# A change to a kernel

A Trainium2 kernel in Tile for eight cores. Each change is traced through the code before it is run; then its result is given, and at the end why.

## The inputs

From the reference program:

~~~python
D_MODEL = 2048
BATCH = 1
SEQ = 512
DEPTH = 1
GRID_W = 64
CTX_LEN = 256
HEAD_DIM = 128
GDN_HEADS = 8
ATTN_HEADS = 8
KV_HEADS = 2
GQA_GROUP = ATTN_HEADS // KV_HEADS
GDN_WIDTH = GDN_HEADS * HEAD_DIM
ATTN_WIDTH = ATTN_HEADS * HEAD_DIM
KV_WIDTH = KV_HEADS * HEAD_DIM
MIX_WIDTH = GDN_WIDTH + ATTN_WIDTH
IN_COLS = 3 * GDN_WIDTH + GDN_WIDTH + 4 * GDN_HEADS + ATTN_WIDTH + 2 * KV_WIDTH + ATTN_WIDTH
CONV_K = 5
CHUNK = 64
Q_BLOCK = 128
ROPE_THETA = 10000.0
ROPE_HALF = HEAD_DIM // 4
EPS = 1e-6
kernel_name = 'hymba_style_gdn_gqa_diffusion_block'
_drawn_inputs = setup_float32
def setup_float32(seed: int = 0) -> dict:
    key = jax.random.key(0)
    ks = jax.random.split(key, 16)
    nrm = jax.random.normal
    dt = jnp.exp(jax.random.uniform(ks[10], (DEPTH, 2, GDN_HEADS), minval=np.log(1e-3), maxval=np.log(1e-1)))
    return {
        'x': nrm(ks[0], (BATCH, SEQ, D_MODEL), jnp.float32),
        'c': nrm(ks[1], (BATCH, D_MODEL), jnp.float32),
        'ctx': nrm(ks[2], (BATCH, CTX_LEN, D_MODEL), jnp.float32),
        'c_ctx': nrm(ks[3], (D_MODEL,), jnp.float32),
        'w_ada': nrm(ks[4], (DEPTH, D_MODEL, 3 * D_MODEL), jnp.float32) * D_MODEL ** -0.5,
        'b_ada': nrm(ks[5], (DEPTH, 3 * D_MODEL), jnp.float32) * 0.02,
        'norm_w': 1.0 + 0.02 * nrm(ks[6], (DEPTH, D_MODEL), jnp.float32),
        'w_in': nrm(ks[7], (DEPTH, D_MODEL, IN_COLS), jnp.float32) * D_MODEL ** -0.5,
        'conv_w': nrm(ks[8], (DEPTH, CONV_K, 3 * GDN_WIDTH), jnp.float32) * CONV_K ** -0.5,
        'a_log': jnp.log(jax.random.uniform(ks[9], (DEPTH, 2, GDN_HEADS), minval=1.0, maxval=16.0)),
        'dt_bias': dt + jnp.log(-jnp.expm1(-dt)),
        'gdn_norm_w': 1.0 + 0.02 * nrm(ks[11], (DEPTH, HEAD_DIM), jnp.float32),
        'q_norm_w': 1.0 + 0.02 * nrm(ks[12], (DEPTH, HEAD_DIM), jnp.float32),
        'k_norm_w': 1.0 + 0.02 * nrm(ks[13], (DEPTH, HEAD_DIM), jnp.float32),
        'w_out': nrm(ks[14], (DEPTH, MIX_WIDTH, D_MODEL), jnp.float32) * MIX_WIDTH ** -0.5,
        'final_norm_w': 1.0 + 0.02 * nrm(ks[15], (D_MODEL,), jnp.float32),
    }
def setup_float32(seed=0):
    import zlib
    import numpy as np
    out = dict(_drawn_inputs(seed))
    spreads = {}
    factors = {'b_ada': 3.036,
     'norm_w': 6.168,
     'gdn_norm_w': 8.0,
     'q_norm_w': 8.0,
     'k_norm_w': 8.0,
     'final_norm_w': 2.754}
    for name, (base, spread) in spreads.items():
        noise = np.random.default_rng([zlib.crc32(name.encode()), seed]).standard_normal(out[name].shape)
        drawn = base * np.exp(spread * noise) if base else spread * noise
        out[name] = __import__('jax').numpy.asarray(drawn.astype(out[name].dtype))
    for name, factor in factors.items():
        out[name] = (out[name] * factor).astype(out[name].dtype)
    return out
def setup_inputs():
    return {k: jnp.asarray(v).astype(jnp.bfloat16) for k, v in setup_float32(0).items()}
~~~

## The kernel

This version passes the check below. Parts that the changes do not touch are left out, as marked.

~~~python
import numpy as np
import ml_dtypes
from concourse import mybir, bass
from concourse.libnrt import PhysicalAddress
from concourse.replica_groups import logical_to_physical_core_id
from concourse.kernels.custom_comms.operand import get_peer_info
BF = mybir.dt.bfloat16
F32 = mybir.dt.float32
AF = mybir.ActivationFunctionType
ALU = mybir.AluOpType
AX = mybir.AxisListType
G8 = [list(range(8))]
EPS = 1e-6
LEVELS = (2, 4, 8, 16, 32, 64)
def input_shard_spec():
    return {
        "w_out": (None, None, "hbm"),
        "final_norm_w": ("hbm",),
    }
def _consts():
    i = np.arange(128)
    ident = np.eye(128)
# ... lines 23 to 30 left out
        same = (i[:, None] // (2 * b)) == (i[None, :] // (2 * b))
# ... lines 32 to 34 left out
        ms.append(np.concatenate([mf, mf.T], axis=1))
# ... lines 36 to 45 left out
def kernel(tc, ins, outs):
# ... lines 47 to 51 left out
    kv_d = nc.dram_tensor("kv_all", [8, 128, 384], F32)
    x, ctx = ins["x"], ins["ctx"]
    w_in, w_ada, w_out = ins["w_in"], ins["w_ada"], ins["w_out"]
    PE, V, S, P, Y = nc.tensor, nc.vector, nc.scalar, nc.gpsimd, nc.sync
    ET = mybir.EngineType
# ... lines 57 to 59 left out
    sb = es.enter_context(tc.sbuf_pool(name="sb", bufs=1))
    wkp = es.enter_context(tc.sbuf_pool(name="wkp", bufs=2))
    ps = es.enter_context(tc.psum_pool(name="ps", bufs=1))
    def T(shape, dt, name, tag=None):
        return sb.tile(shape, dt, name=name, tag=tag or name)
    def acc(name="acc"):
        return ps.tile([128, 512], F32, name=name, tag="acc", bufs=3)
    def wps(name="w", dt=F32, shape=None):
        return ps.tile(shape or [128, 512], dt, name=name, tag="w", bufs=5)
    def mm(out, lhsT, rhs, start, stop, sk=True):
        return PE.matmul(out, lhsT=lhsT, rhs=rhs, start=start, stop=stop, skip_group_check=sk)
    def warm(n):
        wt = wps("warm")
        for _ in range(n):
            mm(wt[:], ident, wad[:, 0, :], True, True)
    def gather(dst, src, pat):
        with tc.collective(replica_groups=G8, shared_outs=[dst], sems=1) as cc:
            inc = cc.remote_dma_broadcast_einops(dst, src, remote_sem=cc.sems[0], repeat=pat)
            cc.wait_inc(cc.sems[0], inc, acquire=[dst])
            return cc.last_trigger
    ppid = nc.gpsimd.partition_id()
# ... lines 81 to 92 left out
    pid = nc.sync.partition_id()
# ... lines 94 to 101 left out
    wad = T([128, 16, 512], BF, "wad")
# ... lines 103 to 112 left out
    UU = (ca[:, 1, :], ca[:, 2, :])
    MB = (ca[:, 4, :], ca[:, 5, :])
    W = {}
    def wload(nm, off, col):
        W[nm] = T([128, 16, 128], BF, "w" + nm)
        return Y.dma_start(out=W[nm][:], in_=w_v[:, :, bass.ds(col * 128 + off, 128)])
# ... lines 119 to 126 left out
    def late(d, t):
        tc.add_manual_dep(d.ins, t.ins.name, mybir.DependencyInfo(mybir.DependencyClass.Sync, mybir.DependencyReason.DATA), reason="behind the exchange")
        return d
# ... lines 130 to 140 left out
    V.tensor_copy(out=ccol[:], in_=pt[:])
    ce = T([128, 32], F32, "ce")
    S.activation(out=ce[:], in_=ccol[:], func=AF.Exp, scale=-1.0)
    V.tensor_scalar(out=ce[:], in0=ce[:], scalar1=1.0, scalar2=None, op0=ALU.add)
    V.reciprocal(out=ce[:], in_=ce[:])
    V.tensor_tensor(out=ce[:], in0=ce[:], in1=ccol[:], op=ALU.mult)
    sc = T([128, 2, 32], BF, "sc")
    V.tensor_copy(out=sc[:, 0], in_=ce[:])
    V.tensor_tensor(out=sc[:, 1], in0=ce[:], in1=sc[:, 0], op=ALU.subtract)
# ... lines 150 to 152 left out
    S.activation(out=scr[:], in_=xs[:], func=AF.Square, accum_out=ssx[:])
    lnx = T([96, 1], F32, "lnx")
    S.activation(out=lnx[:], in_=ssx[:], func=AF.Ln, scale=1.0 / 2048, bias=epsc[0:96, :])
    rsx = T([96, 1], F32, "rsx")
    S.activation(out=rsx[:], in_=lnx[:], func=AF.Exp, scale=-0.5)
    xf = T([96, 2048], F32, "xf")
    for hf in range(2):
        V.tensor_scalar(out=xf[:, hf * 1024:(hf + 1) * 1024], in0=xs[:, hf * 1024:(hf + 1) * 1024], scalar1=rsx[:], scalar2=None, op0=ALU.mult)
# ... lines 161 to 172 left out
    V.tensor_copy(out=cols[:, 64:82], in_=ptb2[:])
    dg = T([128, 15, 128], BF, "dg")
    for n in range(15):
        S.activation(out=dg[:, n, :], in_=ident, func=AF.Copy, scale=cols[:, 67 + n:68 + n])
# ... lines 177 to 182 left out
    V.tensor_copy(out=cols[:, 0:64], in_=ptb[:])
    modm = T([128, 4, 2], F32, "modm")
    V.tensor_copy(out=modm[:], in_=pm[:, :, 0, :])
    V.tensor_tensor(out=modm[:], in0=modm[:], in1=pm[:, :, 1, :], op=ALU.add)
# ... lines 187 to 193 left out
        V.tensor_tensor(out=sh[:, v, :], in0=mod48[:, 0:16, v], in1=cols[:, 16:32], op=ALU.add)
        V.scalar_tensor_tensor(out=am[:, v, :], in0=mod48[:, 16:32, v], scalar=1.0, in1=cols[:, 32:48], op0=ALU.add, op1=ALU.add)
        V.tensor_tensor(out=am[:, v, :], in0=am[:, v, :], in1=cols[:, 0:16], op=ALU.mult)
# ... lines 197 to 209 left out
    S.activation(out=nea[:], in_=al16[0:96, 0:16], func=AF.Exp)
    gv = T([96, 32], F32, "gv")
    S.activation(out=gv[:, 0:16], in_=pg[:, 0:16], func=AF.Exp, scale=-1.0)
    gy = T([96, 16], F32, "gy")
    V.tensor_tensor(out=gy[:], in0=pg[:, 16:32], in1=al16[0:96, 16:32], op=ALU.add)
    V.tensor_scalar(out=gv[:, 0:16], in0=gv[:, 0:16], scalar1=1.0, scalar2=None, op0=ALU.add)
    ga = T([96, 16], F32, "ga")
    V.scalar_tensor_tensor(out=ga[:], in0=gy[:], scalar=-1.0, in1=gy[:], op0=ALU.mult, op1=ALU.max)
    ge = T([96, 16], F32, "ge")
    S.activation(out=ge[:], in_=ga[:], func=AF.Exp, scale=-1.0)
    S.activation(out=ge[:], in_=ge[:], func=AF.Ln, bias=1.0)
    V.reciprocal(out=gv[:, 0:16], in_=gv[:, 0:16])
    V.scalar_tensor_tensor(out=ge[:], in0=gy[:], scalar=0.0, in1=ge[:], op0=ALU.max, op1=ALU.add)
    V.scalar_tensor_tensor(out=gv[:, 16:32], in0=ge[:], scalar=-1.0, in1=nea[:], op0=ALU.mult, op1=ALU.mult)
    gp = T([96, 3, 32], BF, "gp")
    V.tensor_copy(out=gp[:, 0], in_=gv[:])
    V.tensor_tensor(out=gv[:], in0=gv[:], in1=gp[:, 0], op=ALU.subtract)
    V.tensor_copy(out=gp[:, 1], in_=gv[:])
    V.tensor_tensor(out=gp[:, 2], in0=gv[:], in1=gp[:, 1], op=ALU.subtract)
    gpa = T([96, 8, 3, 32], BF, "gpa")
    with tc.collective(replica_groups=G8, shared_outs=[every[0][:], every[1][:], gpa[:]], sems=3) as cc:
        for n in range(2):
            cc.remote_dma_broadcast_einops(every[n][:], mine[n][:], remote_sem=cc.sems[n], repeat="R p k t -> S p R k t")
        trg = cc.last_trigger
        cc.remote_dma_broadcast_einops(gpa[:], gp[:], remote_sem=cc.sems[2], repeat="R p s c -> S p R s c")
        cc.wait_inc(cc.sems[0], 16, acquire=[every[0][:]])
        cc.wait_inc(cc.sems[1], 16, acquire=[every[1][:]])
        cc.wait_inc(cc.sems[2], 16, acquire=[gpa[:]])
    late(Y.dma_start(out=W["v"][:, 8:16, :], in_=wv_src[:, 8:16, :]), trg)
    Y.dma_start(out=ca[:, 1:6, :], in_=ca_v[:, 1:6, :])
    wload("kv", 5152, pid // 2)
    wload("q", 0, pid)
    wload("z", 3072, pid)
    cm = T([128, 7, 2, 128], BF, "cm")
    Y.dma_start(out=cm[:], in_=cm_d[:, :].rearrange("p (l d c) -> p l d c", l=7, d=2))
    wload("za", 5664, pid)
    wload("qa", 4128, pid)
    rp = T([128, 2, 512], F32, "rp")
    Y.dma_start(out=rp[:], in_=rp_d[:, :].rearrange("p (l c) -> p l c", l=2))
    def pmm(a, w, k, sel, start, stop):
        e = every[k // 8]
        if sel == "ctx":
            rhs, o = e[:, :, k % 8, 64:96], a.rearrange("p (r t) -> p r t", r=8)
        elif sel == "lat":
            rhs, o = e[:, :, k % 8, 0:64], a.rearrange("p (r t) -> p r t", r=8)
        else:
            rhs, o = e[:, bass.ds((tpid % 2) * 4, 4), k % 8, :], a.rearrange("p (r t) -> p r t", r=4)
        mm(o, w[:, k, :], rhs, start, stop)
    akl, avl, actx = acc("akl"), acc("avl"), acc("actx")
    def kvp(nm, hf, part):
        al_, co = (akl, 0) if nm == "k" else (avl, 256)
        for k in range(8 * hf, 8 * hf + 8):
            if part == "ctx":
                pmm(actx[:, co:co + 256], W[nm], k, "ctx", k == 0 and nm == "k", k == 15)
            else:
                pmm(al_[:], W[nm], k, "lat", k == 0, k == 15)
    warm(6)
    for nm, hf in (("k", 0), ("v", 0), ("k", 1)):
        kvp(nm, hf, "ctx")
        kvp(nm, hf, "lat")
    wgt = T([128, 16, 256], BF, "wgt")
    xr = T([128, 1024], BF, "xr")
    fw = T([128, 1024], BF, "fw")
    wo = []
    wo_v = w_out[0].rearrange("(k p) c -> p k c", p=128)
    def late_loads():
        Y.dma_start(out=wgt[:], in_=wada_v[:, :, bass.ds(pid * 256 + 4096, 256)])
        Y.dma_start(out=xr[:], in_=x[0, bass.ds((pid // 2) * 128, 128), bass.ds((pid % 2) * 1024, 1024)])
        Y.dma_start(out=fw[:], in_=ins["final_norm_w"][:].partition_broadcast(128))
        wo_load((("wad", range(8, 16)),))
    parts = {}
    def wo_load(which):
        for tg, ks in which:
            t_ = T([128, len(ks), 1024], BF, "wo" + tg, tag=tg)
            for q in range(0, len(ks), 2):
                Y.dma_start(out=t_[:, q:q + 2, :], in_=wo_v[:, ks[0] + q:ks[0] + q + 2, :])
            for q, k in enumerate(ks):
                parts[k] = t_[:, q, :]
    kT = T([128, 768], BF, "kT")
    vT = T([128, 768], BF, "vT")
    qT = T([128, 512], BF, "qT")
    beta = T([128, 6, 2], F32, "beta")
    gcl = T([128, 4, 6], F32, "gcl")
    ng = T([128, 6, 2], F32, "ng")
    ekd = T([128, 6, 2], F32, "ekd")
# ... lines 295 to 297 left out
    GRP = [[(0, 0), (1, 0), (0, 1), (1, 1)], [(c, 0) for c in range(2, 6)], [(c, 1) for c in range(2, 6)]]
    WH = {cd_: (gi, m) for gi, grp in enumerate(GRP) for m, cd_ in enumerate(grp)}
    DT = [T([128, 4, 128], BF, f"DT{gi}") for gi in range(3)]
    def raw_of(nm, n, src, eng):
        raw = T([128, n + 4], BF, f"raw_{nm}{n}")
        P.memset(raw[:, 0:2], 0.0)
        P.memset(raw[:, n + 2:n + 4], 0.0)
        if eng is V:
            V.tensor_copy(out=raw[:, 2:n + 2], in_=src)
        else:
            S.activation(out=raw[:, 2:n + 2], in_=src, func=AF.Copy)
        return raw
    def conv_silu(raw, part, n, dst):
        cp = wps("cp")
        for j in range(5):
            mm(cp[:, 0:n], dg[:, 3 * j + part, :], raw[:, j:j + n], j == 0, j == 4, sk=False)
        th = wkp.tile([128, 512], BF, name="th", tag="th")
        S.activation(out=th[:, 0:n], in_=cp[:, 0:n], func=AF.Tanh, scale=0.5)
        V.scalar_tensor_tensor(out=dst, in0=th[:, 0:n], scalar=1.0, in1=cp[:, 0:n], op0=ALU.add, op1=ALU.mult)
    fillers = []
    def fill(n):
        for _ in range(n):
            if fillers:
                fillers.pop(0)()
    def projf(nm, sel, N, done):
        st = {}
        def piece(q):
            def go():
                if q == 0:
                    st["a"] = acc("a" + nm)
                for k in range(4 * q, 4 * q + 4):
                    pmm(st["a"][:, 0:N], W[nm], k, sel, k == 0, k == 15)
                if q == 3:
                    done(st["a"])
            return go
        return [piece(q) for q in range(4)]
    zs = T([128, 512], BF, "zs")
    zas = T([128, 512], BF, "zas")
    ZA, sgs = [], []
    c80 = T([128, 1], F32, "c80")
    V.memset(c80[:], 80.0)
    def z_fin():
        a = ZA[0]
        sg = wkp.tile([128, 512], F32, name="sg", tag="t1", bufs=1)
        S.activation(out=sg[:], in_=a[:], func=AF.Relu, bias=c80[:])
        S.activation(out=sg[:], in_=sg[:], func=AF.Exp, scale=-1.0, bias=c80[:])
        S.activation(out=sg[:], in_=sg[:], func=AF.Ln, bias=1.0)
        S.activation(out=sg[:], in_=sg[:], func=AF.Exp, scale=-1.0)
        sgs.append(sg)
    def z_mul(after):
        late(V.scalar_tensor_tensor(out=zs[:], in0=ZA[0][:], scalar=cols[:, 64:65], in1=sgs[0][:], op0=ALU.mult, op1=ALU.mult), after)
    def za_done(a):
        th = wkp.tile([128, 512], BF, name="thza", tag="th")
        S.activation(out=th[:], in_=a[:], func=AF.Tanh, scale=0.5)
        V.scalar_tensor_tensor(out=zas[:], in0=th[:], scalar=1.0, in1=a[:], op0=ALU.add, op1=ALU.mult)
        S.preload_act_table_set("natural_log_exp_and_others")
    def q_done(a):
        RQ.append(raw_of("q", 512, a[:], S))
    RQ = []
    def qconv():
        conv_silu(RQ[0], 0, 512, qT[:])
    kvm = T([128, 384], F32, "kvm")
    def kv_done(a):
        V.tensor_copy(out=kvm[:], in_=a[:, 0:384])
    sqa = T([128, 512], BF, "sqa")
    qw = T([128, 512], F32, "qw")
    def qa_done(a):
        S.activation(out=qw[:], in_=a[:], func=AF.Copy, scale=cols[:, 65:66])
        swap(qws, qw)
        wo_load((("xf", range(0, 4)), ("wk", range(4, 6)), ("wv", range(6, 8))))
        wo.extend(parts[k] for k in range(16))
        S.activation(out=sqa[:], in_=a[:], func=AF.Square)
    def vconv():
        conv_silu(rvc, 2, 256, vT[:, 0:256])
        conv_silu(rvl, 2, 512, vT[:, 256:768])
    eg = T([128, 6, 2], F32, "eg")
    egl = T([128, 6, 2], F32, "egl")
    egb = T([128, 6, 2], BF, "egb")
    ckd = T([128, 6, 2], F32, "ckd")
    ktk = T([128, 6, 128], BF, "ktk")
    kE = T([128, 6, 2, 128], BF, "kE")
    kc = T([128, 6, 2, 128], BF, "kc")
    def exps():
        S.activation(out=egl[:], in_=cd(gcl[:, 2:4]), func=AF.Exp)
        S.activation(out=ekd[:], in_=ekd[:], func=AF.Exp)
        S.activation(out=eg[:], in_=cd(gcl[:, 0:2]), func=AF.Exp)
        V.tensor_copy(out=egb[:], in_=eg[:])
        V.tensor_tensor(out=ckd[:], in0=cj[:], in1=ekd[:], op=ALU.mult)
    def ktok():
        ptk = wps("ptk", BF, [128, 6, 128])
        for c in range(6):
            PE.transpose(ptk[:, c, :], kT[:, c * 128:(c + 1) * 128], ident)
        S.activation(out=ktk[:], in_=ptk[:], func=AF.Copy)
        for d in range(2):
            P.tensor_tensor(out=kE[:, :, d, :], in0=ktk[:], in1=eg[:, :, d:d + 1].to_broadcast([128, 6, 128]), op=ALU.mult)
            P.tensor_tensor(out=kc[:, :, d, :], in0=ktk[:], in1=ckd[:, :, d:d + 1].to_broadcast([128, 6, 128]), op=ALU.mult)
    IT = T([128, 4, 2, 128], BF, "IT")
    def intra():
        kq = wps("kq", F32, [128, 4, 128])
        for c in range(2, 6):
            mm(kq[:, c - 2, :], kT[:, c * 128:(c + 1) * 128], qT[:, (c - 2) * 128:(c - 1) * 128], c == 2, True)
        for c in range(2, 6):
            for d in range(2):
                gi, m = WH[c, d]
                V.scalar_tensor_tensor(out=IT[:, c - 2, d, :], in0=DT[gi][:, m, :], scalar=cj[:, c, d:d + 1], in1=kq[:, c - 2, :], op0=ALU.mult, op1=ALU.mult)
    qe = T([128, 2, 512], F32, "qe", tag="wq")
    def qdecay(d):
        def go():
            pe_ = wps("pe_", F32, [128, 4, 128])
            for c in range(2, 6):
                mm(pe_[:, c - 2, :], egb[:, c, d:d + 1].to_broadcast([128, 128]), ident, c == 2, True)
            V.tensor_tensor(out=qe[:, d, :], in0=qT[:], in1=pe_[:].rearrange("p c i -> p (c i)"), op=ALU.mult)
        return go
    roped = []
    rin = T([128, 6], F32, "rin")
    lnq = T([128, 1], F32, "lnq")
    V.memset(lnq[:], float(np.log(0.25)))
    vtk = T([128, 6, 128], BF, "vtk")
    def vtok():
        S.activation(out=rin[:], in_=ssk[:], func=AF.Ln)
        S.activation(out=rin[:], in_=rin[:], func=AF.Exp, scale=0.5, bias=lnq[:])
        ptv = wps("ptv", BF, [128, 6, 128])
        for c in range(6):
            PE.transpose(ptv[:, c, :], vT[:, c * 128:(c + 1) * 128], ident)
        late(V.tensor_tensor(out=vtk[:], in0=ptv[:], in1=rin[:].unsqueeze(2).to_broadcast([128, 6, 128]), op=ALU.mult), roped[-1])
    kT0 = T([128, 2, 4, 96], F32, "kT0")
    vT0 = T([128, 768], F32, "vT0")
    def kv_exchange():
        with tc.collective(replica_groups=G8, shared_outs=[kv_d[:, :, :]], sems=1) as cc:
            inc = cc.remote_dma_broadcast_einops(kv_d[:, :, :], kvm[:], remote_sem=cc.sems[0], repeat="R p t -> S R p t")
            cc.wait_inc(cc.sems[0], inc, acquire=[kv_d[:, :, :]])
        Y.dma_start(out=kT0[:].rearrange("p g r t -> p g (r t)"), in_=kv_d[bass.ds((pid // 4) * 2, 2), :, :].rearrange("g p t -> p g t"))
        Y.dma_start(out=vT0[:].rearrange("p (g t) -> p g t", g=2), in_=kv_d[bass.ds((pid // 4) * 2 + 4, 2), :, :].rearrange("g p t -> p g t"))
        late_loads()
    rq = T([128, 4], F32, "rq")
# ... lines 433 to 435 left out
    kns = T([128, 768], F32, "kns", tag="xs")
    def swap(dst, src):
        for n in range(4):
            Y.dma_start(out=dst[n * 32:(n + 1) * 32, :], in_=src[(n ^ 1) * 32:((n ^ 1) + 1) * 32, :])
    def rope(src, swp, dst, vv):
        t1 = wkp.tile([128, 512], F32, name="t1", tag="t1", bufs=1)
        V.tensor_tensor(out=vv(t1[:]), in0=swp, in1=vv(rp[:, 1, :]), op=ALU.mult)
        P.tensor_tensor(out=dst, in0=src, in1=vv(rp[:, 0, :]), op=ALU.mult)
        roped.append(V.tensor_tensor(out=dst, in0=dst, in1=vv(t1[:]), op=ALU.add))
    qr = T([128, 512], F32, "qr")
    def at_q():
        pqs = wps("pqs", F32, [128, 4])
        for c in range(4):
            mm(pqs[:, c:c + 1], sqa[:, c * 128:(c + 1) * 128], ones[:, 0:1], c == 0, True)
        S.activation(out=rq[:], in_=pqs[:], func=AF.Ln, scale=1.0 / 128, bias=epsc[:])
        S.activation(out=rq[:], in_=rq[:], func=AF.Exp, scale=-0.5, bias=lnh[:])
        rope(qw[:], qws[:], qr[:], lambda t: t)
    sqka = T([128, 768], BF, "sqka")
    kn = T([128, 768], F32, "kn", tag="wkv")
    kr = T([128, 768], F32, "kr", tag="dg")
    k0f = kT0[:].rearrange("p g r t -> p (g r t)")
    rt = lambda t: t.rearrange("p (r t) -> p r t", r=8)
    def at_k0():
        V.tensor_tensor(out=sqka[:], in0=k0f, in1=k0f, op=ALU.mult)
    def at_k1():
        for lo, hi in ((0, 512), (512, 768)):
            pka = wps("pka")
            mm(pka[:, 0:hi - lo], ones, sqka[:, lo:hi], True, True, sk=False)
            S.activation(out=kn[:, lo:hi], in_=pka[:, 0:hi - lo], func=AF.Ln, scale=1.0 / 128, bias=epsc[:])
        S.activation(out=kn[:], in_=kn[:], func=AF.Exp, scale=-0.5)
        V.scalar_tensor_tensor(out=kn[:], in0=kn[:], scalar=cols[:, 66:67], in1=k0f, op0=ALU.mult, op1=ALU.mult)
        swap(kns, kn)
        P.tensor_copy(out=rt(kr[:])[:, :, 64:96], in_=rt(kn[:])[:, :, 64:96])
    def at_k2():
        rope(rt(kn[:])[:, :, 0:64], rt(kns[:])[:, :, 0:64], rt(kr[:])[:, :, 0:64], lambda t: t.rearrange("p (r t) -> p r t", r=8))
    va = T([128, 6, 128], BF, "va")
    def at_v():
        vb16 = T([128, 768], BF, "vb16", tag="sqk")
        P.tensor_copy(out=vb16[:], in_=vT0[:])
        pva = wps("pva", BF, [128, 6, 128])
        for c in range(6):
            PE.transpose(pva[:, c, :], vb16[:, c * 128:(c + 1) * 128], ident)
        S.activation(out=va[:], in_=pva[:], func=AF.Copy)
    pT = T([128, 6, 512], BF, "pT", tag="xT")
    ST = {}
    def at_s(qc):
        def go():
            qs = qr[:, qc * 128:(qc + 1) * 128]
            s1 = acc("s1")
            mm(s1[:], qs, kr[:, 0:512], True, True, sk=False)
            s2 = wps("s2", F32, [128, 256])
            mm(s2[:], qs, kr[:, 512:768], True, True, sk=False)
            mx = wkp.tile([128, 2], F32, name="mx", tag="mx")
            V.reduce_max(out=mx[:, 0:1], in_=s1[:], axis=AX.X)
            V.reduce_max(out=mx[:, 1:2], in_=s2[:], axis=AX.X)
            nb = wkp.tile([128, 1], F32, name="nb", tag="nb")
            V.tensor_tensor(out=nb[:], in0=mx[:, 0:1], in1=mx[:, 1:2], op=ALU.max)
            V.scalar_tensor_tensor(out=nb[:], in0=nb[:], scalar=-1.0, in1=rq[:, qc:qc + 1], op0=ALU.mult, op1=ALU.mult)
            ST[qc] = (s1, s2, nb)
        return go
    def at_e(qc):
        def go():
            s1, s2, nb = ST[qc]
            pp = wkp.tile([128, 768], BF, name="pp", tag="pp")
            sm = wkp.tile([128, 2], F32, name="sm", tag="sm")
            S.activation(out=pp[:, 0:512], in_=s1[:], func=AF.Exp, bias=nb[:], scale=rq[:, qc:qc + 1], accum_out=sm[:, 0:1])
            S.activation(out=pp[:, 512:768], in_=s2[:], func=AF.Exp, bias=nb[:], scale=rq[:, qc:qc + 1], accum_out=sm[:, 1:2])
            rs = wkp.tile([128, 1], F32, name="rs", tag="rs")
            V.tensor_tensor(out=rs[:], in0=sm[:, 0:1], in1=sm[:, 1:2], op=ALU.add)
            V.reciprocal(out=rs[:], in_=rs[:])
            V.tensor_scalar(out=pp[:], in0=pp[:], scalar1=rs[:], scalar2=None, op0=ALU.mult)
            ST[qc] = pp
        return go
    def at_t(qc):
        def go():
            pp = ST[qc]
            ppt = wps("ppt", BF, [128, 6, 128])
            for c in range(6):
                PE.transpose(ppt[:, c, :], pp[:, c * 128:(c + 1) * 128], ident)
            if qc % 2:
                S.activation(out=pT[:, :, qc * 128:(qc + 1) * 128], in_=ppt[:], func=AF.Copy)
            else:
                V.tensor_copy(out=pT[:, :, qc * 128:(qc + 1) * 128], in_=ppt[:])
        return go
    rcva = T([128, 8, 128], BF, "rcva")
    rcvg = T([128, 8, 128], BF, "rcvg", tag="kE")
    def a2a(dst, src):
        with tc.collective(replica_groups=G8, shared_outs=[dst[:]], sems=1) as cc:
            inc = cc.remote_dma_broadcast_einops(dst[:], src[:], remote_sem=cc.sems[0], rearrange="R p S t -> S p R t")
            cc.wait_inc(cc.sems[0], inc, acquire=[dst[:]])
            return cc.last_trigger
    mixa = T([128, 8, 128], BF, "mixa", tag="scr")
    mixg = T([128, 8, 128], BF, "mixg", tag="xs")
    def at_o():
        pao = acc("pao")
        for c in range(6):
            mm(pao[:], va[:, c, :], pT[:, c, :], c == 0, c == 5, sk=False)
        V.scalar_tensor_tensor(out=mixa[:, 0::2, :], in0=pao[:].rearrange("p (b t) -> p b t", b=4), scalar=0.5, in1=zas[:].rearrange("p (b t) -> p b t", b=4), op0=ALU.mult, op1=ALU.mult)
        P.tensor_copy(out=mixa[:, 1::2, :], in_=mixa[:, 0::2, :])
        a2a(rcva, mixa)
    gtm = T([128, 2], F32, "gtm")
    gtall = T([128, 8, 2], F32, "gtall")
    grow = T([128, 1024], F32, "grow", tag="wza")
    def gt_cols():
        pgt = wps("pgt", F32, [128, 2, 2])
        for k in range(16):
            for t in range(2):
                mm(pgt[:, t, :], wgt[:, k, t * 128:(t + 1) * 128], sc[:, :, k], k == 0 and t == 0, k == 15)
        V.tensor_copy(out=gtm[:], in_=pgt[:, :, 0])
        V.tensor_tensor(out=gtm[:], in0=gtm[:], in1=pgt[:, :, 1], op=ALU.add)
        gather(gtall[:], gtm[:], "R p t -> S p R t")
    gt8 = T([128, 2, 8], BF, "gt8")
    def gt_split():
        gt16 = T([128, 16], F32, "gt16")
        V.tensor_tensor(out=gt16[:], in0=gtall[:].rearrange("p r t -> p (r t)"), in1=cols[:, 48:64], op=ALU.add)
        gt8f = T([128, 8], F32, "gt8f")
        V.tensor_copy(out=gt8f[:], in_=gt16[:, bass.ds((vpid % 2) * 8, 8)])
        V.tensor_copy(out=gt8[:, 0], in_=gt8f[:])
        V.tensor_tensor(out=gt8[:, 1], in0=gt8f[:], in1=gt8[:, 0], op=ALU.subtract)
    def gt_rows():
        for hf in range(2):
            pgr = wps("pgr", F32, [128, 4, 128])
            for n in range(4):
                for s in range(2):
                    mm(pgr[:, n, :], gt8[:, s, hf * 4 + n:hf * 4 + n + 1].to_broadcast([128, 128]), ident, n == 0 and s == 0, s == 1)
            S.activation(out=grow[:, hf * 512:(hf + 1) * 512], in_=pgr[:].rearrange("p n c -> p (n c)"), func=AF.Copy)
    def out_attn(n):
        def go():
            for r in range(8):
                mm(pyo[n][:].rearrange("p (h c) -> p h c", h=2), rcva[:, r, :], wo[8 + r].rearrange("p (h b c) -> p h b c", h=2, b=2)[:, :, n, :], r == 0, r == 7)
        return go
    pyo = []
    def kv_last(a):
        kv_done(a)
        kv_exchange()
    fillers += projf("kv", "mix", 384, kv_last) + projf("q", "lat", 512, q_done) + [vconv, qconv]
    zf, qaf = projf("z", "lat", 512, ZA.append), projf("qa", "lat", 512, qa_done)
    fillers += projf("za", "lat", 512, za_done)
    def seq(*fs):
        def go():
            for f in fs:
                f()
        return go
    gsel = T([96, 8, 3, 4], BF, "gsel")
    V.tensor_copy(out=gsel[:].rearrange("p r s m -> p (r s) m"), in_=gpa[:].rearrange("p r s (m h) -> p (r s) m h", h=8)[:, :, :, bass.ds(vpid, 1)].rearrange("p r m h -> p r (m h)"))
    pgc = wps("pgc", F32, [128, 6, 12])
    lat_o = pgc[:, 2:6, :]
    mm(lat_o, idp[0:64, 96:224], gsel[0:64, 0::2].rearrange("p r s m -> p r (s m)"), True, False)
    mm(lat_o, idp[0:64, 32:160], gsel[0:64, 1::2].rearrange("p r s m -> p r (s m)"), False, True)
    for j in range(4):
        o = 160 - 32 * j
        mm(pgc[:, 0:2, :], idp[64:96, o:o + 128], gsel[64:96, j::4].rearrange("p r s m -> p r (s m)"), False, j == 3)
    gct = T([128, 6, 3, 4], F32, "gct")
    V.tensor_copy(out=gct[:].rearrange("p c s m -> p c (s m)"), in_=pgc[:])
    gs = T([128, 3, 6, 2], BF, "gs")
    V.tensor_copy(out=gs[:].rearrange("p s c d -> p c s d"), in_=gct[:, :, :, 2:4])
    V.tensor_tensor(out=beta[:], in0=gct[:, :, 0, 0:2], in1=gct[:, :, 1, 0:2], op=ALU.add)
    V.tensor_tensor(out=beta[:], in0=beta[:], in1=gct[:, :, 2, 0:2], op=ALU.add)
    S.preload_act_table_set("exp_and_others")
    kvp("v", 1, "ctx")
    rkc, rkl = raw_of("k", 256, actx[:, 0:256], S), raw_of("k", 512, akl[:], V)
# ... lines 597 to 600 left out
    for d in range(2):
        for s in range(3):
            mm(pcl[:, 2 + d, :], ones, gs[:, s, :, d], False, s == 2)
    V.tensor_copy(out=gcl[:], in_=pcl[:])
    V.tensor_scalar(out=ng[:], in0=cd(gcl[:, 0:2]), scalar1=-1.0, scalar2=None, op0=ALU.mult)
    V.tensor_tensor(out=ekd[:], in0=cd(gcl[:, 2:4]), in1=ng[:], op=ALU.add)
    kvp("v", 1, "lat")
    conv_silu(rkc, 1, 256, kT[:, 0:256])
    conv_silu(rkl, 1, 512, kT[:, 256:768])
    for gi, grp in enumerate(GRP):
        pd = wps("pd", F32, [128, 4, 128])
        if gi == 0:
            mm(pd[:], ident, ca[:, 4:6, :].unsqueeze(2).to_broadcast([128, 2, 2, 128]), True, False)
        else:
            mm(pd[:], ident, MB[gi - 1].unsqueeze(1).to_broadcast([128, 4, 128]), True, False)
        for m, (c, d) in enumerate(grp):
            for s in range(3):
# ... lines 618 to 622 left out
    V.tensor_tensor(out=sqk[:], in0=kT[:], in1=kT[:], op=ALU.mult)
    pk = wps("pk", F32, [128, 6])
    for c in range(6):
        mm(pk[:, c:c + 1], sqk[:, c * 128:(c + 1) * 128], ones[:, 0:1], c == 0, True)
    V.tensor_scalar(out=ssk[:], in0=pk[:], scalar1=4 * EPS, scalar2=None, op0=ALU.add)
    rk2 = T([128, 6], F32, "rk2")
    V.reciprocal(out=rk2[:], in_=ssk[:])
    V.tensor_tensor(out=cj[:], in0=beta[:], in1=rk2[:].unsqueeze(2).to_broadcast([128, 6, 2]), op=ALU.mult)
    rvc, rvl = raw_of("v", 256, actx[:, 256:512], S), raw_of("v", 512, avl[:], S)
    AT = [T([128, 4, 128], BF, f"AT{gi}") for gi in range(3)]
    kk = []
    for cg in ((0, 1), (2, 3, 4, 5)):
        kk.append(wps("kk", F32, [128, 4, 128]))
        for n, c in enumerate(cg):
            cs = slice(c * 128, (c + 1) * 128)
            mm(kk[-1][:, n, :], kT[:, cs], kT[:, cs], n == 0, True)
    fill(1)
    def bmask(l, gi):
        if gi == 0:
            return cm[:, l].unsqueeze(2).to_broadcast([128, 2, 2, 128])
        return cm[:, l, gi - 1].unsqueeze(1).to_broadcast([128, 4, 128])
    def v4(t, gi):
        return t[:].rearrange("p (d c) i -> p d c i", d=2) if gi == 0 else t[:]
    U, X = [], []
    idb = ident.unsqueeze(1).to_broadcast([128, 4, 128])
    for gi in range(3):
        for m, (c, d) in enumerate(GRP[gi]):
            kkc = kk[0][:, c, :] if c < 2 else kk[1][:, c - 2, :]
            V.scalar_tensor_tensor(out=AT[gi][:, m, :], in0=DT[gi][:, m, :], scalar=cj[:, c, d:d + 1], in1=kkc, op0=ALU.mult, op1=ALU.mult)
        p1 = wkp.tile([128, 4, 128], BF, name="p1", tag=f"pl{gi}")
        V.tensor_tensor(out=v4(p1, gi), in0=v4(AT[gi], gi), in1=bmask(0, gi), op=ALU.mult)
        u = T([128, 4, 128], BF, f"u{gi}")
        V.tensor_tensor(out=u[:], in0=idb, in1=p1[:], op=ALU.subtract)
        fill(2)
        px = wps("pxt", BF, [128, 4, 128])
        for m in range(4):
            PE.transpose(px[:, m, :], u[:, m, :], ident)
        xx = T([128, 4, 128], BF, f"x{gi}")
        S.activation(out=xx[:], in_=px[:], func=AF.Copy)
        U.append(u)
        X.append(xx)
    fillers += [seq(at_k0, at_k1), qaf[0], qaf[1], qaf[2], qaf[3], seq(at_k2, at_v)]
    fillers += [gt_cols, at_q, zf[0], zf[1]]
    fillers += [zf[2], at_s(0), seq(at_e(0), at_s(1)), vtok]
    fillers += [seq(at_e(1), gt_split, at_s(2)), at_s(3), seq(at_e(2), zf[3]), seq(at_t(0), gt_rows)]
    fillers += [seq(at_e(3), at_t(1)), at_t(2), at_t(3), seq(at_o, z_fin)]
    def half(t, m, b, hi):
        v = t[:, m, :].rearrange("p (n t i) -> p n t i", t=2, i=b)
        return v[:, :, 1 if hi else 0, :]
    def halfs(t, ms, b, hi):
        v = t[:, ms, :].rearrange("p m (n t i) -> p (m n) t i", t=2, i=b)
        return v[:, :, 1 if hi else 0, :]
    ms_of = ([(slice(0, 2), 0), (slice(2, 4), 1)], [(slice(0, 4), 0)], [(slice(0, 4), 1)])
    for li, b in enumerate(LEVELS):
        Ys = []
        if li == 1:
            exps()
            ktok()
        for gi in range(3):
            p = wkp.tile([128, 4, 128], BF, name="p", tag=f"pl{gi}")
            eng = P if gi == 2 or (gi == 1 and li >= 3) else V
            eng.tensor_tensor(out=v4(p, gi), in0=v4(AT[gi], gi), in1=bmask(li + 1, gi), op=ALU.mult)
            py = wps("py", F32, [128, 4, 128])
            for m in range(4):
                mm(py[:, m, :], p[:, m, :], X[gi][:, m, :], m == 0, True)
            y = wkp.tile([128, 4, 128], BF, name="y", tag=f"y{gi}", bufs=1)
            S.activation(out=y[:], in_=py[:], func=AF.Copy, scale=-1.0)
            Ys.append(y)
        fill(2)
        last = b == LEVELS[-1]
        for gi in range(3):
            y = Ys[gi]
            z = wps("z", F32, [128, 2, 4, 64])
            first = True
            dirs = [GRP[gi][m][1] for m in range(4)]
            for m in range(4):
                o = z[:, 0, m, :].rearrange("p (n i) -> p n i", i=b)
                mm(o, y[:, m, :], half(U[gi], m, b, dirs[m] == 0), first, True)
                first = False
            if not last:
                for m in range(4):
                    o = z[:, 1, m, :].rearrange("p (n i) -> p n i", i=b)
                    if gi == 1:
                        mm(o, ident, half(X[gi], m, b, dirs[m] == 1), False, False)
                    mm(o, U[gi][:, m, :], half(y, m, b, dirs[m] == 1), False, True)
            for ms, d in ms_of[gi]:
                uv = halfs(U[gi], ms, b, d == 0)
                zz = z[:, 0, ms, :].rearrange("p m (n i) -> p (m n) i", i=b)
                V.tensor_tensor(out=uv, in0=uv, in1=zz, op=ALU.add)
                if not last:
                    xv = halfs(X[gi], ms, b, d == 1)
# ... lines 714 to 729 left out
    oall = [T([128, 4, 2, 516], BF, f"oall{g}", tag=f"every{g}") for g in range(2)]
    for t_ in oall:
        P.memset(t_[:].bitcast(F32), 0.0)
    WU = T([128, 6, 2, 256], BF, "WU", tag="wgt")
# ... lines 734 to 744 left out
    MT = {}
    def trans(n):
        pmm_ = wps("pmm", F32, [128, 2, 128])
        for d in range(2):
            c = order[d][n]
            mm(pmm_[:, d, :], WU[:, c, d, 0:128], kc[:, c, d, :], d == 0, True)
        for d in range(2):
            c = order[d][n]
            MT[c, d] = T([128, 128], BF, f"MT{c}{d}")
            S.activation(out=MT[c, d][:], in_=pmm_[:, d, :], func=AF.Copy, scale=-1.0)
    QP = []
    def qproj(d):
        pq = wps("pq", F32, [128, 4, 128])
        for c in range(2, 6):
            mm(pq[:, c - 2, :], WU[:, c, d, 0:128], IT[:, c - 2, d, :], c == 2, True)
        qp = T([128, 512], BF, f"qp{d}")
        V.tensor_tensor(out=qp[:], in0=qe[:, d, :], in1=pq[:].rearrange("p c i -> p (c i)"), op=ALU.subtract)
        QP.append(qp)
    SI = {}
    cur = [None, None]
    trans(1)
    for n in range(5):
        for d in range(2):
# ... lines 768 to 773 left out
            if n:
                last_s = V.scalar_tensor_tensor(out=sn[:], in0=cur[d][:], scalar=egl[:, c, d:d + 1], in1=pst[:], op0=ALU.mult, op1=ALU.add)
            else:
                V.tensor_copy(out=sn[:], in_=pst[:])
            cur[d] = sn
# ... lines 779 to 787 left out
    for c in range(2, 6):
        o = po[:, (c - 2) * 128:(c - 1) * 128]
        for d in range(2):
            mm(o, WU[:, c, d, 128:256], IT[:, c - 2, d, :], c == 2 and d == 0, False)
            mm(o, SI[c, d][:], QP[d][:, (c - 2) * 128:(c - 1) * 128], False, d == 1)
    sqo = T([128, 512], BF, "sqo")
    S.activation(out=sqo[:], in_=po[:], func=AF.Square)
    pr = wps("pr")
    mm(pr[:], cst[:, 1, :], sqq[:], True, False, sk=False)
    mm(pr[:], cst[:, 2, :], sqq[:], False, False, sk=False)
    mm(pr[:], cst[:, 0, :], sqo[:], False, True, sk=False)
    lno = T([128, 512], F32, "lno", tag="IT")
    eo = T([128, 1], F32, "eo")
    V.memset(eo[:], EPS * 128 * EPS)
    S.activation(out=lno[:], in_=pr[:], func=AF.Ln, bias=eo[:])
    pz = T([128, 512], BF, "pz")
    V.tensor_tensor(out=pz[:], in0=po[:], in1=zs[:], op=ALU.mult)
    rno = T([128, 512], BF, "rno")
    S.activation(out=rno[:], in_=lno[:], func=AF.Exp, scale=-0.5)
    for dup in range(2):
        V.tensor_tensor(out=mixg[:, dup::2, :], in0=rno[:].rearrange("p (b t) -> p b t", b=4), in1=pz[:].rearrange("p (b t) -> p b t", b=4), op=ALU.mult)
    a2a(rcvg, mixg)
    fill(99)
    pyo += [acc(f"py{n}") for n in range(2)]
    for n in range(2):
        out_attn(n)()
    t2 = T([128, 1024], F32, "yt2", tag="wz")
    sy = T([128, 4], F32, "sy")
    ob = T([128, 2, 516], BF, "ob", tag="wqa")
    for n in range(4):
        cs = slice(n * 256, (n + 1) * 256)
        lo = slice((n % 2) * 256, (n % 2) * 256 + 256)
        py_ = pyo[n % 2][:, (n // 2) * 256:(n // 2) * 256 + 256]
        for r in range(8):
            mm(py_, rcvg[:, r, :], wo[r][:, cs], False, r == 7)
        V.tensor_tensor(out=t2[:, cs], in0=py_, in1=grow[:, cs], op=ALU.mult)
        V.tensor_tensor(out=t2[:, cs], in0=t2[:, cs], in1=xr[:, cs], op=ALU.add)
        (V if n == 3 else P).tensor_tensor(out=ob[:, n // 2, lo], in0=t2[:, cs], in1=fw[:, cs], op=ALU.mult)
        sq_ = wkp.tile([128, 512], BF, name="sq_", tag="th")
        S.activation(out=sq_[:, 0:256], in_=t2[:, cs], func=AF.Square, accum_out=sy[:, n:n + 1])
        if n == 2:
            sy1 = T([128, 1], F32, "sy1")
            V.reduce_sum(out=sy1[:], in_=sy[:, 0:3], axis=AX.X)
            V.tensor_copy(out=ob[:, 1, 512:513], in_=sy1[:])
            V.tensor_tensor(out=ob[:, 1, 513:514], in0=sy1[:], in1=ob[:, 1, 512:513], op=ALU.subtract)
    V.tensor_copy(out=ob[:, 1, 514:515], in_=sy[:, 3:4])
    V.tensor_tensor(out=ob[:, 1, 515:516], in0=sy[:, 3:4], in1=ob[:, 1, 514:515], op=ALU.subtract)
    with tc.collective(replica_groups=G8, shared_outs=[oall[0][:], oall[1][:]], sems=2) as cc:
        for arm in tc.SwitchCoreId([ET.Pool], n=128):
            rank = arm.logical % 8
            if rank:
                dst = PhysicalAddress.from_phys(logical_to_physical_core_id(arm.logical - rank, arm.pa.node_id))
                peer = get_peer_info(arm.pa, dst)
                for n, lo, hi in ((0, 0, 512), (1, 0, 256), (1, 256, 516)):
                    cc.remote_dma(oall[rank // 4][:, rank % 4, n, lo:hi], ob[:, n, lo:hi], remote_sem=cc.sems[rank // 4], pid=peer.peer_pid, routing_id=peer.peer_routing_id, dma_engine_mask=peer.peer_dma_mask)
            else:
                cc.wait_entry_barrier(synchronizes=[oall[0][:], oall[1][:]])
                for g in range(2):
                    total = 0
                    for r in range(max(1, 4 * g), 4 * g + 4):
                        src = PhysicalAddress.from_phys(logical_to_physical_core_id(arm.logical + r, arm.pa.node_id))
                        total += 3 * bin(get_peer_info(src, arm.pa).peer_dma_mask).count("1")
                    cc.wait_inc(cc.sems[g], total, acquire=[oall[g][:]])
    fin = T([128, 4, 2048], BF, "fin", tag="wad")
    rf = T([128, 2, 2], F32, "rf")
    tail = None
    V.tensor_tensor(out=sy1[:], in0=sy1[:], in1=sy[:, 3:4], op=ALU.add)
    for g in range(2):
        og = oall[g]
        red = V.reduce_sum(out=rf[:, g], in_=og[:, :, :, 512:516].rearrange("p (b s) n c -> p b (s n) c", b=2), axis=AX.XY)
        if g:
            late(red, tail)
        else:
            V.tensor_tensor(out=rf[:, 0, 0:1], in0=rf[:, 0, 0:1], in1=sy1[:], op=ALU.add)
        S.activation(out=rf[:, g], in_=rf[:, g], func=AF.Ln, scale=1.0 / 2048, bias=epsc[:])
        S.activation(out=rf[:, g], in_=rf[:, g], func=AF.Exp, scale=-0.5)
        for b in range(2):
            for s_ in range(2):
                o = fin[:, 2 * g + b, s_ * 1024:(s_ + 1) * 1024].rearrange("p (n c) -> p n c", n=2)
                i = og[:, 2 * b + s_, :, 0:512] if g + b + s_ else ob[:, :, 0:512]
                if b and s_:
                    S.activation(out=o, in_=i, func=AF.Copy, scale=rf[:, g, b:b + 1])
                else:
                    tail, was = V.tensor_scalar(out=o, in0=i, scalar1=rf[:, g, b:b + 1], scalar2=None, op0=ALU.mult), tail
                    if was is not None:
# ... lines 873 to 879 left out
~~~

## The check

Each version is built for the chip and then run in the instruction-level simulator with its race detector on. The run must end, and the outputs must be finite and agree with the reference within bounds. A version can fail by a data race, a semaphore race, a deadlock, NaN or inf, wrong values, a read of memory that it has not written, or a refusal by the build. The simulator fills memory that was never written with NaN and refuses most reads of bytes that still belong to an earlier tile. Tile gives a tile its slot at its first write; tiles of one tag take their slots in the order in which the code first writes them, while other ready work may be reordered; a deadlock over slots is found when the kernel is built.

## Change 1, to the kernel above

~~~diff
--- before.py
+++ after.py
@@ -276,7 +276,6 @@
         Y.dma_start(out=wgt[:], in_=wada_v[:, :, bass.ds(pid * 256 + 4096, 256)])
         Y.dma_start(out=xr[:], in_=x[0, bass.ds((pid // 2) * 128, 128), bass.ds((pid % 2) * 1024, 1024)])
         Y.dma_start(out=fw[:], in_=ins["final_norm_w"][:].partition_broadcast(128))
-        wo_load((("wad", range(8, 16)),))
     parts = {}
     def wo_load(which):
         for tg, ks in which:
@@ -333,29 +332,29 @@
         return [piece(q) for q in range(4)]
     zs = T([128, 512], BF, "zs")
     zas = T([128, 512], BF, "zas")
-    ZA, sgs = [], []
+    ZA, ZZ, sgs = [], [], []
     c80 = T([128, 1], F32, "c80")
     V.memset(c80[:], 80.0)
-    def z_fin():
-        a = ZA[0]
+    def sigm(a):
         sg = wkp.tile([128, 512], F32, name="sg", tag="t1", bufs=1)
         S.activation(out=sg[:], in_=a[:], func=AF.Relu, bias=c80[:])
         S.activation(out=sg[:], in_=sg[:], func=AF.Exp, scale=-1.0, bias=c80[:])
         S.activation(out=sg[:], in_=sg[:], func=AF.Ln, bias=1.0)
         S.activation(out=sg[:], in_=sg[:], func=AF.Exp, scale=-1.0)
-        sgs.append(sg)
+        return sg
+    def z_fin():
+        sgs.append(sigm(ZA[0]))
     def z_mul(after):
         late(V.scalar_tensor_tensor(out=zs[:], in0=ZA[0][:], scalar=cols[:, 64:65], in1=sgs[0][:], op0=ALU.mult, op1=ALU.mult), after)
-    def za_done(a):
-        th = wkp.tile([128, 512], BF, name="thza", tag="th")
-        S.activation(out=th[:], in_=a[:], func=AF.Tanh, scale=0.5)
-        V.scalar_tensor_tensor(out=zas[:], in0=th[:], scalar=1.0, in1=a[:], op0=ALU.add, op1=ALU.mult)
-        S.preload_act_table_set("natural_log_exp_and_others")
+    def za_fin():
+        sg = sigm(ZZ[0])
+        V.tensor_tensor(out=zas[:], in0=ZZ[0][:], in1=sg[:], op=ALU.mult)
     def q_done(a):
         RQ.append(raw_of("q", 512, a[:], S))
     RQ = []
     def qconv():
         conv_silu(RQ[0], 0, 512, qT[:])
+        S.preload_act_table_set("natural_log_exp_and_others")
     kvm = T([128, 384], F32, "kvm")
     def kv_done(a):
         V.tensor_copy(out=kvm[:], in_=a[:, 0:384])
@@ -364,8 +363,6 @@
     def qa_done(a):
         S.activation(out=qw[:], in_=a[:], func=AF.Copy, scale=cols[:, 65:66])
         swap(qws, qw)
-        wo_load((("xf", range(0, 4)), ("wk", range(4, 6)), ("wv", range(6, 8))))
-        wo.extend(parts[k] for k in range(16))
         S.activation(out=sqa[:], in_=a[:], func=AF.Square)
     def vconv():
         conv_silu(rvc, 2, 256, vT[:, 0:256])
@@ -465,6 +462,8 @@
         S.activation(out=kn[:], in_=kn[:], func=AF.Exp, scale=-0.5)
         V.scalar_tensor_tensor(out=kn[:], in0=kn[:], scalar=cols[:, 66:67], in1=k0f, op0=ALU.mult, op1=ALU.mult)
         swap(kns, kn)
+        wo_load((("wad", range(8, 16)), ("xf", range(0, 4)), ("wk", range(4, 6)), ("wv", range(6, 8))))
+        wo.extend(parts[k] for k in range(16))
         P.tensor_copy(out=rt(kr[:])[:, :, 64:96], in_=rt(kn[:])[:, :, 64:96])
     def at_k2():
         rope(rt(kn[:])[:, :, 0:64], rt(kns[:])[:, :, 0:64], rt(kr[:])[:, :, 0:64], lambda t: t.rearrange("p (r t) -> p r t", r=8))
@@ -530,7 +529,7 @@
         pao = acc("pao")
         for c in range(6):
             mm(pao[:], va[:, c, :], pT[:, c, :], c == 0, c == 5, sk=False)
-        V.scalar_tensor_tensor(out=mixa[:, 0::2, :], in0=pao[:].rearrange("p (b t) -> p b t", b=4), scalar=0.5, in1=zas[:].rearrange("p (b t) -> p b t", b=4), op0=ALU.mult, op1=ALU.mult)
+        V.tensor_tensor(out=mixa[:, 0::2, :], in0=pao[:].rearrange("p (b t) -> p b t", b=4), in1=zas[:].rearrange("p (b t) -> p b t", b=4), op=ALU.mult)
         P.tensor_copy(out=mixa[:, 1::2, :], in_=mixa[:, 0::2, :])
         a2a(rcva, mixa)
     gtm = T([128, 2], F32, "gtm")
@@ -570,7 +569,7 @@
         kv_exchange()
     fillers += projf("kv", "mix", 384, kv_last) + projf("q", "lat", 512, q_done) + [vconv, qconv]
     zf, qaf = projf("z", "lat", 512, ZA.append), projf("qa", "lat", 512, qa_done)
-    fillers += projf("za", "lat", 512, za_done)
+    zaf = projf("za", "lat", 512, ZZ.append)
     def seq(*fs):
         def go():
             for f in fs:
@@ -661,11 +660,13 @@
         S.activation(out=xx[:], in_=px[:], func=AF.Copy)
         U.append(u)
         X.append(xx)
-    fillers += [seq(at_k0, at_k1), qaf[0], qaf[1], qaf[2], qaf[3], seq(at_k2, at_v)]
-    fillers += [gt_cols, at_q, zf[0], zf[1]]
-    fillers += [zf[2], at_s(0), seq(at_e(0), at_s(1)), vtok]
-    fillers += [seq(at_e(1), gt_split, at_s(2)), at_s(3), seq(at_e(2), zf[3]), seq(at_t(0), gt_rows)]
-    fillers += [seq(at_e(3), at_t(1)), at_t(2), at_t(3), seq(at_o, z_fin)]
+    fillers += [qaf[0], qaf[1]]
+    fillers += [qaf[2], qaf[3], seq(at_k0, at_k1), zaf[0]]
+    fillers += [zaf[1], zaf[2], seq(zaf[3], at_q), seq(at_k2, at_v)]
+    fillers += [gt_cols, at_s(0), seq(at_e(0), at_s(1)), seq(za_fin, zf[0])]
+    fillers += [zf[1], seq(at_e(1), at_s(2)), seq(vtok, at_t(0)), seq(at_e(2), at_s(3))]
+    fillers += [seq(gt_split, at_t(1)), at_e(3), zf[2], at_t(2)]
+    fillers += [at_t(3), at_o, seq(zf[3], z_fin), gt_rows]
     def half(t, m, b, hi):
         v = t[:, m, :].rearrange("p (n t i) -> p n t i", t=2, i=b)
         return v[:, :, 1 if hi else 0, :]
@@ -814,7 +815,8 @@
     t2 = T([128, 1024], F32, "yt2", tag="wz")
     sy = T([128, 4], F32, "sy")
     ob = T([128, 2, 516], BF, "ob", tag="wqa")
-    for n in range(4):
+    sy1 = T([128, 1], F32, "sy1")
+    def piece(n):
         cs = slice(n * 256, (n + 1) * 256)
         lo = slice((n % 2) * 256, (n % 2) * 256 + 256)
         py_ = pyo[n % 2][:, (n // 2) * 256:(n // 2) * 256 + 256]
@@ -826,28 +828,37 @@
         sq_ = wkp.tile([128, 512], BF, name="sq_", tag="th")
         S.activation(out=sq_[:, 0:256], in_=t2[:, cs], func=AF.Square, accum_out=sy[:, n:n + 1])
         if n == 2:
-            sy1 = T([128, 1], F32, "sy1")
             V.reduce_sum(out=sy1[:], in_=sy[:, 0:3], axis=AX.X)
             V.tensor_copy(out=ob[:, 1, 512:513], in_=sy1[:])
             V.tensor_tensor(out=ob[:, 1, 513:514], in0=sy1[:], in1=ob[:, 1, 512:513], op=ALU.subtract)
-    V.tensor_copy(out=ob[:, 1, 514:515], in_=sy[:, 3:4])
-    V.tensor_tensor(out=ob[:, 1, 515:516], in0=sy[:, 3:4], in1=ob[:, 1, 514:515], op=ALU.subtract)
     with tc.collective(replica_groups=G8, shared_outs=[oall[0][:], oall[1][:]], sems=2) as cc:
-        for arm in tc.SwitchCoreId([ET.Pool], n=128):
-            rank = arm.logical % 8
-            if rank:
-                dst = PhysicalAddress.from_phys(logical_to_physical_core_id(arm.logical - rank, arm.pa.node_id))
-                peer = get_peer_info(arm.pa, dst)
-                for n, lo, hi in ((0, 0, 512), (1, 0, 256), (1, 256, 516)):
-                    cc.remote_dma(oall[rank // 4][:, rank % 4, n, lo:hi], ob[:, n, lo:hi], remote_sem=cc.sems[rank // 4], pid=peer.peer_pid, routing_id=peer.peer_routing_id, dma_engine_mask=peer.peer_dma_mask)
-            else:
-                cc.wait_entry_barrier(synchronizes=[oall[0][:], oall[1][:]])
-                for g in range(2):
-                    total = 0
-                    for r in range(max(1, 4 * g), 4 * g + 4):
-                        src = PhysicalAddress.from_phys(logical_to_physical_core_id(arm.logical + r, arm.pa.node_id))
-                        total += 3 * bin(get_peer_info(src, arm.pa).peer_dma_mask).count("1")
-                    cc.wait_inc(cc.sems[g], total, acquire=[oall[g][:]])
+        def send(parts_, wait=False, enter=False):
+            for arm in tc.SwitchCoreId([ET.Pool], n=128):
+                rank = arm.logical % 8
+                if rank:
+                    dst = PhysicalAddress.from_phys(logical_to_physical_core_id(arm.logical - rank, arm.pa.node_id))
+                    peer = get_peer_info(arm.pa, dst)
+                    for n, lo, hi in parts_:
+                        cc.remote_dma(oall[rank // 4][:, rank % 4, n, lo:hi], ob[:, n, lo:hi], remote_sem=cc.sems[rank // 4], pid=peer.peer_pid, routing_id=peer.peer_routing_id, dma_engine_mask=peer.peer_dma_mask)
+                else:
+                    if enter:
+                        cc.wait_entry_barrier(synchronizes=[oall[0][:], oall[1][:]])
+                    if wait:
+                        for g in range(2):
+                            total = 0
+                            for r in range(max(1, 4 * g), 4 * g + 4):
+                                src = PhysicalAddress.from_phys(logical_to_physical_core_id(arm.logical + r, arm.pa.node_id))
+                                total += 4 * bin(get_peer_info(src, arm.pa).peer_dma_mask).count("1")
+                            cc.wait_inc(cc.sems[g], total, acquire=[oall[g][:]])
+        piece(0)
+        send([(0, 0, 256)], enter=True)
+        piece(1)
+        send([(0, 256, 512)])
+        piece(2)
+        piece(3)
+        V.tensor_copy(out=ob[:, 1, 514:515], in_=sy[:, 3:4])
+        V.tensor_tensor(out=ob[:, 1, 515:516], in0=sy[:, 3:4], in1=ob[:, 1, 514:515], op=ALU.subtract)
+        send([(1, 0, 256), (1, 256, 516)], wait=True)
     fin = T([128, 4, 2048], BF, "fin", tag="wad")
     rf = T([128, 2, 2], F32, "rf")
     tail = None
~~~

### Trace

1. Hunks in order.
- `late_loads`: drops the wo_load of tag `wad`.
- Activations: `sigm` factored out (wkp tag `t1`, bufs=1); `za_done` (Tanh) becomes `za_fin` through `ZZ`; the table preload moves to `qconv`.
- `qa_done`: drops wo_load of `xf`, `wk`, `wv` and `wo.extend`.
- `at_k1`: gains all four wo_loads and `wo.extend`.
- `at_o`: tensor_tensor without the 0.5.
- Fillers: `za` leaves the first list and becomes `zaf`; the later list is reordered.
- Tail: the loop body becomes `piece(n)`, `sy1` is made earlier, and the final transfer becomes three `send` calls with four parts; the wait uses `4 *`.

2. Weights. Are all sixteen `parts` present? `("wad", range(8, 16)), ("xf", range(0, 4)), ("wk", range(4, 6)), ("wv", range(6, 8))` gives 8-15, 0-3, 4-5, 6-7, and `wo.extend(parts[k] for k in range(16))` follows. First read is `wo[8 + r]` in `out_attn`, after `fill(99)`, so `at_k1` has run by then. The previous tenants (w_ada block, `xf`, W["k"], W["v"]) have their printed reads before the level loop, and every load moved later than before. `fin`, also tag `wad`, is still first written after `out_attn`. On the Y queue the loads stand behind `swap(kns, kn)`, which needs only V's `kn`; nothing that `kn` needs waits on those loads. No cycle.

3. Filler count. Before: 4 + 4 + 2 + 4 = 14, then 6 + 4 + 4 + 4 + 4 = 22, total 36. After: 10, then 2 + 4·6 = 26, total 36. Two `fill(1)` and three `fill(2)` pop 8 ahead of the level loop: kv0-3 and q0-3 in both versions. 28 remain in both. `z_fin` moves from the last place to the last but one, so whatever left-out fill served `z_mul` still delivers `sgs[0]` in time. The last place is now `gt_rows`, whose `grow` is first read in `piece(0)`, after `fill(99)`.

4. Order of q3 and these 28, numbered from q3 = 1.
- vconv 2, qconv 3, qaf 4-7, at_k0/at_k1 8, zaf0-2 9-11, zaf3/at_q 12, at_k2/at_v 13.
- gt_cols 14, at_s(0) 15, at_e(0)/at_s(1) 16, za_fin/zf0 17.
- zf1 18, at_e(1)/at_s(2) 19, vtok/at_t(0) 20, at_e(2)/at_s(3) 21.
- gt_split/at_t(1) 22, at_e(3) 23, zf2 24, at_t(2) 25, at_t(3) 26, at_o 27, zf3/z_fin 28, gt_rows 29.

`at_s(0)` reads `qr` (12) and `kr` (8 and 13): written. `vtok` uses `roped[-1]`, now the rope of `at_k2` at 13: present and earlier. `vtk` was produced at 21 and is now at 20, so its left-out reader sees it no later. `at_o` needs `zas` (17), `va` (13) and `pT` (20, 22, 25, 26): all written. `gt8` (22) precedes `gt_rows`.

5. Slots of `acc`, three. aqa is last read in `qa_done` at 7. aza is live 9-17. At 15 s1_0 joins. At 16 `at_e(0)` reads s1_0 and then s1_1 is taken: at most three live. At 17 `za_fin` ends aza before zf0 takes az. az stays until `z_mul`; s1_1 ends in 19 before s1_2 is taken, s1_2 in 21 before s1_3, s1_3 at 23, pao at 27. Three suffice. In strict rotation pao would land on az's slot, but Tile takes slots from a free pool, so the held az does not block it.

6. Slots of `w`, five. Could a long-held s2 starve the loop? s2_1 is live 16-19, s2_2 19-21, s2_3 21-23, one at a time. The printed loop's `py` and `z` tiles are each drained by S or V, and a filler adds one or two. No drain waits on a later filler. Fills in lines 714-744 and 768-787 are left out, but an s2 is only one slot of five.

7. wkp tags. `pp` has two: pp0 (16), pp1 (19), then pp2 at 21 needs pp0, which `at_t(0)` read at 20; pp3 at 23 needs pp1, read at 22. `nb`: nb2 at 19 is written after `at_e(1)` read nb1. `t1` has one: rope of at_q (12), rope of at_k2 (13), sg of za (17, ended by the `zas` multiply), sg of z (28, held to `z_mul`). Is there a `t1` writer after 28? `gt_rows` writes none, so it closes.

8. `every` and `oall`. `zf[3]` moves close to the end and reads `every[1]`. Could `oall1`, tag `every1`, be memset first? Lines hiding fills prevent saying whether 28 comes before or after the memset in the code. If after, the release of `every1` still depends on all its accessors, and by data zf3 needs only az, W["z"] and `every`, none of which waits on `oall`. The memset is merely delayed; WU and the scan do not read `oall`. A similar delay holds for tag `wz`, where `t2` comes after `fill(99)`. `grow` in the slot of W["za"] is written at 29, after zaf3 at 12.

9. Values. Old: `zas` = (tanh(a/2)+1)·a = 2·silu(a), then 0.5. New: relu(a+80), exp(80−r) = exp(−a) capped near 5.5e34, ln(1+·), exp(−·) = sigmoid(a); times a gives silu, and the 0.5 is gone. They agree, and fp32 does not overflow. Both new V tensor_tensors have one PSUM input and one SBUF input; the Trainium skill's PSUM page lets a VectorE instruction take one tensor from PSUM. The preload in `qconv` follows the last Tanh in the code (vconv 2, qconv 3); the ScalarE page says the load is normally placed before any activation that needs one.

10. The tail pieces. `sy1` is created before use but first written at n == 2, and read after that. `piece(0)` writes `ob[:, 0, 0:256]`, `piece(1)` 256:512 of half 0, `piece(2)` half 1 0:256 plus 512:514, `piece(3)` 256:512, and the two V lines 514:516. Sends read 0:256, 256:512, then 0:256 and 256:516 of half 1. Every byte has its writer before its send, and no later piece writes bytes that an earlier send may still be reading.

11. Semaphores. Each sender issues 1 + 1 + 2 = 4 remote DMAs, each raising its sem by the mask's bit count. `total += 4 * ...` sums three senders for g = 0 (r = 1, 2, 3) and four for g = 1 (r = 4..7). With b bits: 12b and 16b, equal to what arrives. Only the full total is awaited, so partial arrivals cannot release it.

12. Barrier. Rank 0 calls `wait_entry_barrier` in the first send only and `wait_inc` in the third; in the second its arm is empty. Senders call no barrier in either version, so remote_dma must handle entry itself. Does a second switch inside one collective wait on entry again? The printed lines do not show the builder's bookkeeping; `enter=True` appearing once fits a barrier per collective. Could Pool's early wait stall a peer? Each core reaches it after receiving `rcvg`, and each core's a2a send precedes its own wait, so no core waits on a later action of another.

13. Weighing. Weights, filler order, slots, values, byte ranges and counts all close. The riskiest new access is the split transfer into `oall` with compute between the sends; it closes on `4 * bin(...)` matching the four parts and on the `acquire=[oall[g][:]]` before any `og` read. What remains open is the handling of repeated switches in one collective, which could end in a hang or a semaphore complaint. The forecast is that the version passes.

Verdict before the run: it passes the check (chance of passing: 80 in 100).

### Result

The version passed the check.

## Why change 1 passed

A near version deadlocked:

~~~text
concourse.bass_interp.DeadlockException: Deadlock detected!
Tile oall1_1463 (needed by I-1465, InstMemset from kernel.py::733) is waiting for a slot of tag 'every1' of pool 'sb' (bufs=1); all of that tag's slots are held by every1_311.
Tile pp_1350 (needed by I-1352, InstActivation from kernel.py::500) is waiting for a slot of tag 'pp' (without tag= or offset=, a tile's tag is its name) of pool 'wkp' (bufs=2); all of that tag's slots are held by pp_1223, pp_1283.
Tile ppt_1401 (needed by I-1402, InstMatmult from kernel.py::513) is waiting for a slot of tag 'w' of pool 'ps' (bufs=5); all of that tag's slots are held by py_1370, py_1379, py_1388, s2_1293, s2_1360.
[cut]
~~~

From that version to this one:

~~~diff
--- before.py
+++ after.py
@@ -665,6 +665,6 @@
     fillers += [zaf[1], zaf[2], seq(zaf[3], at_q), seq(at_k2, at_v)]
     fillers += [gt_cols, at_s(0), seq(at_e(0), at_s(1)), seq(za_fin, zf[0])]
-    fillers += [zf[1], seq(at_e(1), at_s(2)), vtok, seq(at_e(2), at_s(3))]
-    fillers += [seq(gt_split, at_t(0)), at_t(1), at_e(3), seq(zf[2], at_t(2))]
+    fillers += [zf[1], seq(at_e(1), at_s(2)), seq(vtok, at_t(0)), seq(at_e(2), at_s(3))]
+    fillers += [seq(gt_split, at_t(1)), at_e(3), zf[2], at_t(2)]
     fillers += [at_t(3), at_o, seq(zf[3], z_fin), gt_rows]
     def half(t, m, b, hi):
~~~

The place most easily broken is the two-slot `pp` tag inside the reordered fillers. `at_e(qc)` writes a new `pp`, and `at_t(qc)` reads it for the last time. The third `pp`, from `at_e(2)`, therefore needs `at_t(0)` to be able to run first. `seq(vtok, at_t(0)), seq(at_e(2), at_s(3))` ensures that.

The near version had `vtok, seq(at_e(2), at_s(3))` and only then `seq(gt_split, at_t(0))`. Its message shows `pp_1350` waiting while `pp_1223` and `pp_1283`, likely those of `at_e(0)` and `at_e(1)`, hold both slots. The transpose that would free the first needs `ppt_1401`. That tile finds all five `w` slots held by three `py` tiles and by `s2_1293` and `s2_1360`. `s2_1293`, likely from `at_s(2)`, can be released only by the `at_e(2)` that is waiting for `pp`, which closes the cycle. What keeps the three `py` tiles undrained is not shown. The kernel above also has `at_e(2)` before `at_t(0)` and passes, so that order alone does not deadlock; the `w` slots must be held as well.

The `oall1` wait on `every1_311` is likely a consequence, since `zf[3]` has the same late place in both versions. In the code of the passing version `ppt` for block 0 is first written before the third `pp`. The rule of slots at first write, in code order within a tag, comes from the check's description; the waits come from the message, and the readers that join them into a cycle come from the code.

On a chip. No chip run of this version is shown, and a pass in the simulator leaves that open.

The trace in hindsight. The forecast was right. Step 7 decided it: "pp2 at 21 needs pp0, which `at_t(0)` read at 20" is exactly the order that the near version lacked.

Step 6 is false where it says of s2 "one at a time" and "only one slot of five". That is code order. Slots can overlap, and the near run shows `s2_1293` and `s2_1360` held together, beside three `py`. Its live ranges also omit s2_0, written at 15 and read at 16.

Step 2 is false where it says that every load moved later. The `wad` load did, but the loads of `xf`, `wk` and `wv` moved earlier: in the numbering of step 4, `qa_done` ran them at 12 in the old order, and `at_k1` runs them at 8 in the new one.

Steps 3, 6 and 8 rested partly on fills in left-out lines. The pass settles for this build and simulator the doubts of step 8 about the `oall` memset and of step 12 about three switches in one collective.

To carry over. When fillers are reordered in Tile code, check for each small tag that the last reader of the oldest tile stands before the write that needs its slot, or at least that this reader's own PSUM slot is not held by tiles waiting on that write.
